# A change to a kernel

A Trainium2 kernel in raw Bass. Each change is traced through the code before it is run; then its result is given, and at the end why.

## The inputs

From the reference program:

~~~python
D_MODEL = 1024
BATCH = 1
SEQ = 256
DEPTH = 1
SB_WIDTH = D_MODEL // 2
SB_HEAD_DIM = 64
SB_HEADS = SB_WIDTH // SB_HEAD_DIM
SB_BLOCK = 128
HGRN_WIDTH = D_MODEL // 2
HGRN_HEAD_DIM = 128
HGRN_HEADS = HGRN_WIDTH // HGRN_HEAD_DIM
HGRN_CHUNK = 64
N_EXPERTS = 32
TOP_K = 4
D_FF = D_MODEL
SWIGLU_ALPHA = 1.702
SWIGLU_LIMIT = 7.0
EXPERT_BLOCK = 128
DEEPNORM_ALPHA = (2 * DEPTH) ** 0.25
DEEPNORM_BETA = (8 * DEPTH) ** -0.25
LN_EPS = 1e-5
RMS_EPS = 1e-6
IN_SPLITS = (SB_WIDTH, SB_WIDTH, SB_WIDTH, HGRN_WIDTH, HGRN_WIDTH, HGRN_WIDTH, HGRN_WIDTH, D_MODEL, D_MODEL)
IN_WIDTH = sum(IN_SPLITS)
D_CONV = D_MODEL
CONV_A_WIDTH = 3
EXPAND = 2
D_INNER = EXPAND * D_MODEL
HEAD_DIM = 64
N_HEADS = D_INNER // HEAD_DIM
N_GROUPS = 4
D_STATE = 128
SSD_CONV_WIDTH = 4
CHUNK = 128
D_XBC = D_INNER + 2 * N_GROUPS * D_STATE
D_FF_2 = 2816
FFN_CONV_WIDTH = 3
N_IN = 2 * D_MODEL + 3 * D_CONV + D_INNER + D_XBC + N_HEADS
EPS = 1e-5
DT_MIN = 1e-3
DT_MAX = 1e-1
def setup_inputs(seed=0):
    out = dict(first_inputs(seed))
    for name, value in second_inputs(seed + 1).items():
        if name != "x":
            out[name + "_2"] = value
    return out
def setup_inputs(seed=0):
    import zlib
    import numpy as np
    out = dict(_drawn_inputs(seed))
    spreads = {}
    factors = {'hgrn_lb_logits': 8.0,
     'hgrn_norm_g': 4.742,
     'router_b': 4.801,
     'expert_b_up': 8.0,
     'expert_b_down': 8.0,
     'ssd_conv_b_2': 4.252,
     'd_skip_2': 8.0,
     'ssd_norm_w_2': 5.812,
     'norm_ffn_w_2': 4.445,
     'ffn_conv_b_2': 6.36,
     'final_norm_w_2': 2.781}
    for name, (base, spread) in spreads.items():
        noise = np.random.default_rng([zlib.crc32(name.encode()), seed]).standard_normal(out[name].shape)
        drawn = base * np.exp(spread * noise) if base else spread * noise
        out[name] = __import__('jax').numpy.asarray(drawn.astype(out[name].dtype))
    for name, factor in factors.items():
        out[name] = (out[name] * factor).astype(out[name].dtype)
    return out
~~~

## The kernel

This version passes the check below. Parts that the changes do not touch are left out, as marked.

~~~python
from collections import namedtuple
from contextlib import ExitStack
import numpy as np
import concourse.bass as bass
from concourse import mybir
from concourse.alu_op_type import AluOpType as ALU
FP32 = mybir.dt.float32
F32R = mybir.dt.float32r
INT32 = mybir.dt.int32
ACT = mybir.ActivationFunctionType
LOG_EXP = "natural_log_exp_and_others"
AX = mybir.AxisListType
P = 128
T = 256
TT = T // P
D = 1024
KD = D // P
# ... lines 18 to 21 left out
N_EXPERTS, TOP_K, SLOTS = 32, 4, 64
EXPERT_UNITS = 6
PASSES = T // SLOTS
# ... lines 25 to 28 left out
SHARED = ["identity", "strict_upper", "causal", "strict_lower", "ones", "mean512", "stack_iota"]
MIXER1 = ["neg_tri", "neg_diag", "neg_ones", "mean128"] + [f"level{h}" for h in HALVES]
def shape_constants():
    a, b = np.arange(P)[:, None], np.arange(P)[None, :]
    c = {
        "identity": a == b,
# ... lines 35 to 51 left out
class Count:
    def __init__(self, eng, sem):
        self.eng, self.sem, self.n = eng, sem, 0
    def add(self, ins):
        ins.then_inc(self.sem, 1)
        self.n += 1
        return self.n
    def wait(self, n=None):
        self.eng.wait_ge(self.sem, self.n if n is None else n)
class Stream:
    def __init__(self, s, sem, name, w_hi, w_lo):
        self.s, self.w_hi, self.w_lo = s, w_hi, w_lo
        self.full = s.raw_full[name]
        self.hi_done = sem(f"{name}_hi_done")
        self.lo_done = sem(f"{name}_lo_done")
        self.gemm_done = sem(f"{name}_gemm_done")
# ... lines 68 to 73 left out
    def hi(self, act, q, s, size, gemms=None):
# ... lines 75 to 77 left out
        act.activation(self.w_hi[:, s, 0:size], self.s.raw[:, s, 0:size], ACT.Copy).then_inc(self.hi_done, 1)
# ... lines 79 to 90 left out
def features_out(pe, bank, w, x, j, kt, first=True, last=True, wait_k=None):
    shared = not (first and last)
    for t in range(2):
        for k in range(kt):
# ... lines 95 to 97 left out
            m = product3(pe, bank[:, t * T:(t + 1) * T], (w[0][:, k, c], w[1][:, k, c]),
                         (x[0][:, k, :], x[1][:, k, :]), first and k == 0 and (t == 0 or not shared), last and k == kt - 1, shared)
# ... lines 100 to 107 left out
def rows_out(pe, banks, w, kt, x_of, first, last, tile_done, unit_done):
    for t in range(TT):
        c = slice(t * P, (t + 1) * P)
        for k in range(kt):
            m = product3(pe, banks[t][:, :], (x_of(0, k)[:, c], x_of(1, k)[:, c]), (w[0][:, k, :], w[1][:, k, :]),
                         first and k == 0, last and k == kt - 1)
# ... lines 114 to 138 left out
def mixer1(nc, A, s, out_dbg=None):
    with ExitStack() as ctx:
        def sb(name, shape, dt=FP32):
            return ctx.enter_context(nc.sbuf_tensor(name, shape, dt))
        sems = []
        def sem(name):
            sems.append(nc.alloc_semaphore(name))
            return sems[-1]
# ... lines 147 to 164 left out
        rw, rb = sb("router_w", [P, KD, N_EXPERTS]), sb("router_b", [P, N_EXPERTS])
        lg = sb("logits", [P, TT, N_EXPERTS])
        rt = sb("route_tmp", [P, TT, 6, N_EXPERTS])
        top, cnt = sb("top8", [P, TT, 8]), sb("route_cols", [P, 16])
        alpha_identity, gate_t = sb("alpha_identity", [P, P]), sb("gate_t", [N_EXPERTS, T])
        def C(name):
            return s.con[:, SHARED.index(name), :] if name in SHARED else con1[:, MIXER1.index(name), :]
# ... lines 172 to 189 left out
        st = Stream(s, sem, "m1", w_hi, w_lo)
        evacuated = [sem(f"m1_evacuated{i}") for i in range(2)]
        x_loaded, con_loaded, con1_loaded, small_loaded, ln_loaded = sem("x_loaded"), sem("con_loaded"), sem("con1_loaded"), sem("small_loaded"), sem("ln_loaded")
        rows_zero, rows_loaded, cols_ready = sem("rows_zero"), sem("rows_loaded"), sem("cols_ready")
        tr_done, tr_hi, tr_free = sem("tr_done"), sem("tr_hi"), sem("tr_free")
        act_own, dve_own = sem("m1_act_own"), sem("m1_dve_own")
        z_mm, z_out, sp_raw, sp_ready, tri_mm, w_sum, w_exp, pv_mm = (sem(n) for n in (
            "z_mm", "z_out", "sp_raw", "sp_ready", "tri_mm", "w_sum", "w_exp", "pv_mm"))
        sb_hi_done, sb_done = sem("sb_hi_done"), sem("sb_done")
        f_ready, lf_ready, q_tanh, e_args, e_ready, qk_ready, lv_mm, lv_tmp, lv_add, cross_out = (sem(n) for n in (
            "f_ready", "lf_ready", "q_tanh", "e_args", "e_ready", "qk_ready", "lv_mm", "lv_tmp", "lv_add", "cross_out"))
        o_mm, o_copy, o_square, ms_mm, rstd_ready, o_gated, hg_hi_done, hg_done = (sem(n) for n in (
            "o_mm", "o_copy", "o_square", "ms_mm", "rstd_ready", "o_gated", "hg_hi_done", "hg_done"))
        sbr_out, hgr_out, merged_hi, merged_done = (sem(n) for n in ("sbr_out", "hgr_out", "merged_hi", "merged_done"))
        bias_loaded, bias_mm, bias_ready = sem("bias_loaded"), sem("bias_mm"), sem("bias_ready")
        out_first, alpha_ready = sem("out_first"), sem("alpha_ready")
        gate_mm, gate_out = sem("gate_mm"), sem("gate_out")
        var_ready, ln_rstd, h_ready, ht_mm, ht_out, lg_mm = (sem(n) for n in (
            "var_ready", "ln_rstd", "h_ready", "ht_mm", "ht_out", "lg_mm"))
        top_ready, ex_ready, mask_ready, pos_mm, g_ready = (sem(n) for n in (
            "top_ready", "ex_ready", "mask_ready", "pos_mm", "g_ready"))
        SEG = {"sq": 0, "sk": 512, "sv": 1024, "hq": 1536, "hf": 2048, "hi": 2560, "hg": 3072, "gate": 3584}
        order = [(n, c) for n in ("sq", "sk", "sv", "hf", "hq", "hi", "hg") for c in (0, 1)]
        order += [("gate", c) for c in range(8)]
# ... lines 214 to 228 left out
        with nc.Block() as block:
# ... lines 230 to 261 left out
            def _(pool):
                pool.memset(s.rows[:, :, :], 0.0).then_inc(rows_zero, 1)
# ... lines 264 to 268 left out
                for name, (tile, r, n) in s.row_map.items():
# ... lines 270 to 275 left out
                    pool.dma_start(s.rows[r:r + n, tile, :], src).then_inc(rows_loaded, 16)
# ... lines 277 to 285 left out
            def _(act):
                own = Count(act, act_own)
                for c in range(4):
                    act.wait_ge(tr_done, c + 1)
                    act.activation(x_hi[:, 2 * c:2 * c + 2, :].rearrange("p a t -> p (a t)"), s.bank[2 + c][:, :], ACT.Copy).then_inc(tr_hi, 1)
# ... lines 291 to 298 left out
                def z_copy(g):
                    for h in range(4):
# ... lines 301 to 303 left out
                        act.activation(z[:, h, :, :].rearrange("p b t -> p (b t)"), s.bank[2 + h][:, 0:384], ACT.Copy).then_inc(z_out, 1)
# ... lines 305 to 317 left out
                def sb_out(g):
                    act.wait_ge(pv_mm, g + 1)
                    act.activation(pair(sb_hi, g), s.bank[6 + g][:, :], ACT.Copy).then_inc(sb_hi_done, 1)
                evac(0, pair(q_t, 0), ACT.Copy, SB_DIM ** -0.5)
                evac(1, pair(q_t, 1), ACT.Copy, SB_DIM ** -0.5)
                evac(2, pair(k_t, 0), ACT.Copy)
                evac(3, pair(k_t, 1), ACT.Copy)
# ... lines 325 to 327 left out
                for c in range(2):
                    evac(4 + c, tok(v_tok, c), ACT.Copy)
                act.wait_ge(tr_done, 4 + 3)
                act.activation(s.cols[:, 0:3, :].rearrange("p a t -> p (a t)"), s.bank[6][:, 0:384], ACT.Copy).then_inc(cols_ready, 1)
# ... lines 332 to 345 left out
                for c in range(2):
                    evac(10 + c, tok(i_tok, c), ACT.Copy)
                sb_out(0)
                sb_out(1)
                for n in range(12, NW):
# ... lines 351 to 355 left out
                    if j == 1:
                        act.wait_ge(lv_mm, 1)
                        act.activation(score[:, :, 1, :], s.bank[2][:, :].rearrange("p (h t) -> p h t", h=4), ACT.Copy).then_inc(cross_out, 1)
                for c in range(2):
                    act.wait_ge(o_mm, c + 1)
                    act.activation(pair(Q4, c), s.bank[6 + c][:, :], ACT.Copy).then_inc(o_copy, 1)
# ... lines 362 to 370 left out
                for h in range(4):
                    act.activation(hg_hi[:, h, :], Q4[:, h, :], ACT.Copy, scale=half_g[:, h:h + 1]).then_inc(hg_hi_done, 1)
                act.wait_ge(bias_mm, 1)
                for gk in range(4):
                    act.activation(s.bias_t[:, :, gk, :], s.bank[4][:, P * gk:P * gk + P].rearrange("p (e c) -> p e c", c=4), ACT.Copy).then_inc(bias_ready, 1)
                split_hi(act, NW + 4)
                for c in range(4):
                    act.wait_ge(hgr_out, c + 1)
                    act.activation(pair(x_hi, c), pair(gates, c), ACT.Copy, scale=0.5).then_inc(merged_hi, 1)
# ... lines 380 to 387 left out
                for c in range(4):
                    act.wait_ge(ht_mm, c + 1)
                    act.activation(hT[:, 4 * (c % 2):4 * (c % 2) + 4, P * (c // 2):P * (c // 2) + P],
                                   s.bank[HT_BANK[c]][:, :].rearrange("p (k t) -> p k t", k=4), ACT.Copy).then_inc(ht_out, 1)
# ... lines 392 to 395 left out
                act.activation(gate_t[:, :], s.bank[1][0:N_EXPERTS, 0:T], ACT.Copy).then_inc(gate_out, 1)
            @block.vector
            def _(dve):
                own = Count(dve, dve_own)
                step = own.add
                def sync_step(ins):
                    own.add(ins)
# ... lines 403 to 405 left out
                step(dve.memset(s.slot[:, :, PASSES * N_EXPERTS:], -1.0))
                dve.wait_ge(con_loaded, 16)
                dve.tensor_scalar(alpha_identity[:, :], C("identity"), DEEPNORM_ALPHA, None, op0=ALU.mult).then_inc(alpha_ready, 1)
# ... lines 409 to 415 left out
                diag = lambda name: C(name).unsqueeze(1).unsqueeze(1).to_broadcast([P, 4, 2, P])
# ... lines 417 to 435 left out
                dve.tensor_copy(s.rows[0:16, 0, :].rearrange("p (a c) -> p a c", a=2),
                                s.dskip[0:16, :].unsqueeze(2).to_broadcast([16, 2, 64])).then_inc(rows_zero, 1)
# ... lines 438 to 471 left out
                for h in range(4):
                    for t in range(TT):
                        c = slice(t * P, (t + 1) * P)
                        step(dve.tensor_tensor_scan(hb[:, h, c], C("ones"), hlf[:, h, c], 0.0, op0=ALU.mult, op1=ALU.add))
# ... lines 476 to 485 left out
                def exponent_args(j):
                    if j == 0:
                        last = hb[:, :, P - 1:P].to_broadcast([P, 4, P])
                        dve.tensor_tensor(E4[:, :, 0:P], last, hb[:, :, 0:P], ALU.subtract).then_inc(e_args, 1)
                        dve.tensor_copy(E4[:, :, P:T], hb[:, :, P:T]).then_inc(e_args, 1)
                    else:
                        h = HALVES[j - 1]
                        (b0, b1), (e0, e1) = halves(b_f, h), halves(E, h)
                        ref = b0[:, :, h - 1:h].to_broadcast([P, 512 // h, h])
# ... lines 495 to 497 left out
                for j in range(10):
# ... lines 499 to 517 left out
                    if 2 <= j:
                        m = j - 1
                        name = f"level{HALVES[m - 1]}" if m < 8 else "identity"
                        mask = C(name).unsqueeze(1).to_broadcast([P, 4, P])
# ... lines 522 to 524 left out
                        for c in range(2):
                            src = s.bank[(2 if m % 2 else 4) + c][:, :].rearrange("p (b t) -> p b t", b=4)
                            if m == 1:
                                for hh in range(2):
                                    ins = dve.tensor_tensor(score[:, 2 * c + hh, 0:3:2, :], src[:, 2 * hh:2 * hh + 2, :], mask[:, 0:2, :], ALU.mult)
                                    if hh:
                                        ins.then_inc(lv_tmp, 1)
                                    else:
                                        step(ins)
# ... lines 534 to 596 left out
                for t in range(TT):
                    thr = top[:, t, TOP_K - 1:TOP_K]
                    step(dve.tensor_scalar(rt[:, t, 1, :], lg[:, t, :], thr, None, op0=ALU.is_gt))
                    step(dve.tensor_scalar(rt[:, t, 2, :], lg[:, t, :], thr, None, op0=ALU.is_equal))
                own.wait()
                for t in range(TT):
                    step(dve.tensor_reduce(cnt[:, 2 + t:3 + t], rt[:, t, 1, :], AX.X, ALU.add))
                    step(dve.tensor_tensor_scan(rt[:, t, 3, :], C("ones")[:, 0:N_EXPERTS], rt[:, t, 2, :], 0.0, op0=ALU.mult, op1=ALU.add))
# ... lines 605 to 626 left out
                for t in range(TT):
                    dve.tensor_scalar(s.gate[:, t, :], rt[:, t, 0, :], cnt[:, 8 + t:9 + t], None, op0=ALU.mult).then_inc(g_ready, 1)
# ... lines 629 to 635 left out
                for b in range(1, PASSES):
                    step(dve.tensor_scalar(cnt[:, 10 + b:11 + b], cnt[:, 10:11], float(SLOTS * b), float(N_EXPERTS), op0=ALU.is_gt, op1=ALU.mult))
                own.wait()
                for t in range(TT):
                    for b in range(PASSES):
                        step(dve.tensor_scalar(s.slot[:, t, N_EXPERTS * b:N_EXPERTS * b + N_EXPERTS], rt[:, t, 5, :], -1.0 - SLOTS * b, None, op0=ALU.add))
# ... lines 642 to 645 left out
                step(dve.tensor_scalar(s.n_steps[0:1, 0:1], cnt[0:1, 15:16], float(N_EXPERTS), None, op0=ALU.add))
                own.wait()
            @block.tensor
            def _(pe):
                pe.wait_ge(con_loaded, 16)
                pe.wait_ge(x_loaded, 16)
                for c in range(4):
                    for i in range(4):
                        k, t = 2 * c + i // 2, i % 2
                        m = pe.transpose(s.bank[2 + c][:, P * i:P * i + P], s.h[:, t, k * P:k * P + P], C("identity"))
# ... lines 656 to 676 left out
                def tri_products(g):
# ... lines 678 to 681 left out
                    for hh in range(4):
                        bank = s.bank[2 + hh]
                        pe.matmul(bank[:, 0:128], lhsT=C("neg_tri"), rhs=spl[:, hh, 0, :], start=True, stop=True)
                        pe.matmul(bank[:, 128:256], lhsT=C("neg_tri"), rhs=spl[:, hh, 1, :], start=True, stop=False)
                        pe.matmul(bank[:, 128:256], lhsT=C("neg_ones"), rhs=spl[:, hh, 2, :], start=False, stop=True)
                        pe.matmul(bank[:, 256:384], lhsT=C("neg_tri"), rhs=spl[:, hh, 2, :], start=True, stop=True).then_inc(tri_mm, 1)
# ... lines 688 to 708 left out
                for i in range(3):
                    pe.transpose(s.bank[6][:, P * i:P * i + P], s.rows[:, i, :], C("identity")).then_inc(tr_done, 1)
# ... lines 711 to 767 left out
                def mean_squares():
                    for c in range(2):
                        pe.wait_ge(o_square, c + 1)
                        pe.matmul(s.bank[2 + c][:, :], lhsT=C("mean128"), rhs=K[:, 512 * c:512 * c + 512], start=True, stop=True).then_inc(ms_mm, 1)
# ... lines 772 to 774 left out
                for gk in range(4):
                    m = pe.transpose(s.bank[4][:, P * gk:P * gk + P], s.bias_rows[:, gk:512:4], C("identity"))
# ... lines 777 to 784 left out
                for u in range(NO_UNITS):
# ... lines 786 to 790 left out
                    rows_out(pe, s.bank[2 * c:2 * c + 2], st.w(n % 3, 4, 512), 4, lambda part, k: merged_part(part, 4 * kh + k),
                             kh == 0, kh == 1, out_first, st.gemm_done)
                pe.wait_ge(bias_ready, 4)
                for c in range(4):
                    t = c // 2
                    pe.wait_ge(h_ready, t + 1)
                    for i in range(4):
                        k = 4 * (c % 2) + i
                        m = pe.transpose(s.bank[HT_BANK[c]][:, P * i:P * i + P], s.h[:, t, k * P:k * P + P], C("identity"))
# ... lines 800 to 804 left out
                m.then_inc(lg_mm, 1)
                pe.wait_ge(alpha_ready, 1)
                for t in range(TT):
                    for c in range(2):
                        pe.matmul(s.bank[ACC + 2 * t + c][:, :], lhsT=alpha_identity[:, :], rhs=s.h[:, t, 512 * c:512 * c + 512], start=True, stop=True)
                pe.wait_ge(mask_ready, 2)
                m0, m1 = rt[:, 0, 1, :], rt[:, 1, 1, :]
                pe.matmul(s.bank[2][:, 0:32], lhsT=C("strict_upper"), rhs=m0, start=True, stop=True)
                pe.matmul(s.bank[2][:, 32:64], lhsT=C("strict_upper"), rhs=m1, start=True, stop=False)
                pe.matmul(s.bank[2][:, 32:64], lhsT=C("ones"), rhs=m0, start=False, stop=True)
                pe.matmul(s.bank[2][:, 64:96], lhsT=C("ones"), rhs=m0, start=True, stop=False)
                pe.matmul(s.bank[2][:, 64:96], lhsT=C("ones"), rhs=m1, start=False, stop=True).then_inc(pos_mm, 1)
                pe.wait_ge(g_ready, 2)
                for t in range(TT):
                    m = pe.transpose(s.bank[1][0:N_EXPERTS, P * t:P * t + P], s.gate[:, t, :], C("identity"))
                m.then_inc(gate_mm, 1)
                pe.wait_ge(gate_out, 1)
                for t in range(TT):
                    for c in range(2):
                        pe.matmul(s.bank[ACC + 2 * t + c][:, :], lhsT=gate_t[:, P * t:P * t + P], rhs=s.b_down[:, 512 * c:512 * c + 512],
                                  start=False, stop=True, skip_group_check=True)
        nc.clear_and_free_semaphores(sems)
        nc.all_engine_barrier()
def experts(nc, A, s):
    UNITS = EXPERT_UNITS
    DVE_STEPS = 5 + 2 * 2
    with ExitStack() as ctx:
        def sb(name, shape, dt=FP32):
            return ctx.enter_context(nc.sbuf_tensor(name, shape, dt))
        sems = []
        def sem(name):
            sems.append(nc.alloc_semaphore(name))
            return sems[-1]
# ... lines 838 to 851 stand in the diff
         gather_mm, gather_out, scatter_mm, scatter_out, y_out, scattered, cleared, bias_now_ready, dve_own) = (sem(n) for n in (
# ... lines 853 to 858 stand in the diff
        ACC = 4
        U, TB = (s.bank[0], s.bank[1]), (s.bank[2], s.bank[3])
        rows = (slice(0, SLOTS), slice(SLOTS, P))
        def n_steps(eng):
            return eng.value_load(s.n_steps[0:1, 0:1], min_val=N_EXPERTS, max_val=PASSES * N_EXPERTS)
        def sync(sp):
            s.load_first(sp, 2)
            n = n_steps(sp)
            with sp.Fori(0, n - 1) as i:
                for u in range(UNITS):
                    sp.wait_ge(unit_mm, i * UNITS + u + 1)
                    load(sp, u, (i + 1) % N_EXPERTS)
            sp.wait_ge(up_out, n * 2)
            for i in range(2):
                s.load_first(sp, i)
        def gpsimd(pool):
            pool.dma_start(ln_gb[:, 0, :], A["ln2_g"][0].partition_broadcast(P)).then_inc(ln_loaded, 16)
# ... lines 876 to 898 stand in the diff
            s.back.hi(act, 0, 0, KD * COLS)
            act.preload_act_table_set(LOG_EXP)
            for t in range(TT):
# ... lines 902 to 930 stand in the diff
                    dve.wait_ge(turned, i * 2 + b + 1)
                    dve.tensor_tensor(both.rearrange("p g k n -> p (g k) n").rearrange("p a (h n) -> p a h n", h=2),
                                      TB[b][:, :].rearrange("p (a h n) -> p a h n", a=4, h=2),
                                      bias_now[:, :, 2 * b:2 * b + 2].unsqueeze(3).to_broadcast([P, 4, 2, SLOTS]), ALU.add).then_inc(bank_t_read, 1)
                    dve.wait_ge(bank_t_read, i * 2 + b + 1)
                    glu, lin = pre[:, b, :, 0, :], pre[:, b, :, 1, :]
                    dve.tensor_scalar(glu, glu, 7.0, None, op0=ALU.min).then_inc(glu_ready, 1)
                    dve.tensor_scalar(lin, lin, 7.0, -7.0, op0=ALU.min, op1=ALU.max).then_inc(dve_own, 1)
                for b in range(2):
                    glu, lin = pre[:, b, :, 0, :], pre[:, b, :, 1, :]
                    g = tanh[:, b, :, :]
                    dve.wait_ge(tanh_ready, i * 2 + b + 1)
                    dve.scalar_tensor_tensor(out=g, in0=g, scalar=1.0, in1=glu, op0=ALU.add, op1=ALU.mult).then_inc(dve_own, 1)
                    dve.wait_ge(dve_own, base + 5 + 2 + b + 1)
                    dve.scalar_tensor_tensor(out=act_t[:, b, :, :, :].rearrange("p g h n -> p g (h n)"), in0=lin, scalar=1.0, in1=g,
                                             op0=ALU.add, op1=ALU.mult).then_inc(act_ready, 1)
                bias_copy(i + 1).then_inc(bias_now_ready, 1)
            own = Count(dve, ln_own)
            norm = LayerNorm(dve, own, s.h, stats, mv, var_ready, ln_rstd, ln_gb[:, 0, :], ln_gb[:, 1, :], h_ready)
            for t in range(TT):
                dve.wait_ge(scattered, t + 1)
                for c in range(2):
                    own.add(dve.bn_stats(stats[:, t, c, :], s.bank[ACC + 2 * t + c][:, :]))
                norm.moments(t)
            dve.wait_ge(ln_loaded, 32)
            for t in range(TT):
                norm.centre(t, [s.bank[ACC + 2 * t + c][:, :] for c in range(2)])
                norm.scale(t)
# ... lines 959 to 970 stand in the diff
                m.then_inc(scatter_mm, 1)
            def scatter_rows(t):
                for c in range(2):
                    m = pe.matmul(s.bank[ACC + 2 * t + c][:, :], lhsT=scatter[rows[c], P * t:P * t + P], rhs=y_rows[rows[c], :],
                                  start=False, stop=True, skip_group_check=True)
                return m
            def up_part(u, b, first, last):
                w = weights[u].rearrange("p (a n) -> p a n", a=2)
                for a in range(2):
                    for half in range(2):
                        c = 2 * b + half
                        m = pe.matmul(U[b][rows[half], :], lhsT=xg[:, 2 * u + a, :], rhs=w[:, a, 512 * c:512 * c + 512],
                                      start=(first and a == 0), stop=(last and a == 1))
                return m
            def turn(b):
                for gk in range(4):
                    m = pe.transpose(TB[b][:, P * gk:P * gk + P], up_rows[:, b, gk:512:4], C("identity"))
                m.then_inc(turned, 1)
            def down_part(b):
                w = weights[4 + b].rearrange("p (c g n) -> p c g n", c=2, g=2)
                for half in range(2):
                    for g in range(2):
                        for c in range(2):
                            m = pe.matmul(U[0][rows[c], :], lhsT=act_t[:, b, g, half, :], rhs=w[:, half, g, 512 * c:512 * c + 512],
# ... lines 995 to 1000 stand in the diff
                pe.wait_ge(gather_out, i + 1)
                pe.wait_ge(full[0], (i + 1) * 16)
# ... lines 1003 to 1011 stand in the diff
                    up_part(u, 1, False, False).then_inc(unit_mm, 1)
                pe.wait_ge(full[3], (i + 1) * 16)
                up_part(3, 0, False, True).then_inc(first_mm, 1)
                up_part(3, 1, False, True).then_inc(unit_mm, 1)
# ... lines 1016 to 1030 stand in the diff
def mixer2(nc, A, s):
    XBC_TAPS, A_TAPS, N_HEADS, N_GROUPS = 4, 3, 32, 4
    with ExitStack() as ctx:
        def sb(name, shape, dt=FP32):
            return ctx.enter_context(nc.sbuf_tensor(name, shape, dt))
        sems = []
        def sem(name):
            sems.append(nc.alloc_semaphore(name))
            return sems[-1]
        u_hi, u_lo = sb("u_hi", [P, KD, T], F32R), sb("u_lo", [P, KD, T], F32R)
        ya_hi, ya_lo = sb("ya_hi", [P, KD, T], F32R), sb("ya_lo", [P, KD, T], F32R)
        bcv = sb("b_c_v", [P, 24, T])
        xbc = sb("x_b_c", [P, 24, T])
        zt = sb("z", [P, 16, T])
        gates = sb("gates_2", [P, 16, T])
        x_tok = bcv[:, 8:24, :].rearrange("p a t -> p (a t)").rearrange("p (t f) -> p t f", t=TT)
        decay = bcv[:, 0:6, :].rearrange("p a t -> p (a t)").rearrange("p (r h b) -> p r h b", r=2, h=2)
        squares = [bcv[:, 6:8, :].rearrange("p a t -> p (a t)"), sb("squares", [P, 2 * T])[:, :]]
        cbm = xbc[:, 16:22, :].rearrange("p a t -> p (a t)").rearrange("p (g n) -> p g n", g=4)
        mv = sb("rms_mv", [P, TT, 3])
        w_dt, dt_bias, a_col = sb("w_dt", [P, KD, N_HEADS]), sb("dt_bias", [P, N_HEADS]), sb("a_log", [P, N_HEADS])
        dt, loga = sb("dt", [P, TT, N_HEADS]), sb("log_a", [P, TT, N_HEADS])
        dt_tmp = sb("dt_tmp", [P, TT, N_HEADS])
        shift = sb("decay_shift", [P, 3, N_HEADS])
        acum_hi, acum_lo = sb("acum_hi", [N_HEADS, T], F32R), sb("acum_lo", [N_HEADS, T], F32R)
        pick = sb("pick_head", [N_HEADS, N_HEADS], F32R)
        rstd = sb("group_rstd", [P, T])
        half_w = sb("half_norm_w", [P, 16])
        C = lambda name: s.con[:, SHARED.index(name), :]
        diag = rstd
        diag = diag[:, :].rearrange("p (t c) -> p t c", t=TT)
        squares_of_h = zt[:, 0:4, :].rearrange("p a t -> p (a t)")
        st = s.back
        evac_sem = [sem(f"m3_evac{i}") for i in range(4)]
        (par_loaded, half_ready, r_ready, diag_ready, ut_mm, ut_hi, ut_lo, dt_mm, dt_raw, dt_ready, acum_mm,
         shift_ready, act_own, dve_own, pool_own) = (sem("m3_" + n) for n in (
            "par_loaded", "half_ready", "r_ready", "diag_ready", "ut_mm", "ut_hi", "ut_lo", "dt_mm", "dt_raw", "dt_ready",
            "acum_mm", "shift_ready", "act_own", "dve_own", "pool_own"))
        tap_done, xbc_ready, cv_ready, conv_a, ya_ready, ya_hi_done, ya_done = (sem("m3_" + n) for n in (
            "tap_done", "xbc_ready", "cv_ready", "conv_a", "ya_ready", "ya_hi_done", "ya_done"))
        (cb_mm, cbm_ready, xt_mm, xtok_ready, row_mm, decay_ready, m_ready, y_mm, y_ready, z_tanh, gated, squared,
         ms_mm, rstd_ready, normed, y_hi, y_done) = (sem("m3_" + n) for n in (
            "cb_mm", "cbm_ready", "xt_mm", "xtok_ready", "row_mm", "decay_ready", "m_ready", "y_mm", "y_ready", "z_tanh",
            "gated", "squared", "ms_mm", "rstd_ready", "normed", "y_hi", "y_done"))
        merged, merged_hi, merged_done, out_first, h_done = (sem("m3_" + n) for n in (
# ... lines 1076 to 1115 left out
        def gpsimd(pool):
# ... lines 1117 to 1129 left out
            for g in range(N_GROUPS):
# ... lines 1131 to 1137 left out
                pool.tensor_tensor(xbc[:, 4 * g:4 * g + 4, :], xbc[:, 4 * g:4 * g + 4, :],
                                   rstd[:, :].unsqueeze(1).to_broadcast([P, 4, T]), ALU.mult).then_inc(normed, 1)
        def scalar(act):
            own = Count(act, act_own)
            split_hi(act, 1)
            for t in range(TT):
# ... lines 1144 to 1148 left out
                act.activation(diag[:, t, :], C("identity"), ACT.Copy, scale=mv[:, t, 2:3]).then_inc(diag_ready, 1)
            for k in range(KD):
                act.wait_ge(ut_mm, k // 2 + 1)
                act.activation(u_hi[:, k, :], s.bank[3 + k // 2][:, T * (k % 2):T * (k % 2) + T], ACT.Copy, scale=s.col("norm_mix_w_2", k)).then_inc(ut_hi, 1)
            split_hi(act, 2)
            own.add(act.activation(pick[:, :], C("identity")[0:N_HEADS, 0:N_HEADS], ACT.Copy))
# ... lines 1155 to 1166 left out
            for n in range(12):
                evac(n, pair(bcv, n), ACT.Copy)
                split_hi(act, n + 3)
            def ya_part(j):
                act.wait_ge(ya_ready, j + 1)
                act.activation(pair(ya_hi, j), pair(bcv, j), ACT.Copy).then_inc(ya_hi_done, 1)
# ... lines 1173 to 1207 left out
            def group_hi(g):
# ... lines 1209 to 1212 left out
                for i in range(4):
                    act.activation(dst[:, 4 * (g % 2) + i, :], xbc[:, 4 * g + i, :], ACT.Copy,
                                   scale=half_w[:, 4 * g + i:4 * g + i + 1]).then_inc(y_hi, 1)
            for n in range(24, 44):
# ... lines 1217 to 1227 left out
                if n == 24:
                    act.wait_ge(acum_mm, 1)
                    for b, scale in ((0, 1.0), (1, -1.0), (2, 1.0)):
                        own.add(act.activation(shift[:, b, :], s.bank[7][:, 32 * b:32 * b + 32], ACT.Copy, scale=scale))
                    own.wait()
                    act.activation(acum_hi[:, :], s.bank[7][0:N_HEADS, P:P + T], ACT.Copy).then_inc(shift_ready, 1)
# ... lines 1234 to 1245 left out
            for n in range(45, 55):
                if n < 51:
                    split_hi(act, n + 3)
                if 48 <= n < 52:
                    act.wait_ge(merged, n - 47)
                    act.activation(pair(ya_hi, n - 48), pair(gates, n - 44), ACT.Copy, scale=0.5).then_inc(merged_hi, 1)
                if n >= 51:
                    split_hi(act, n + 3)
        def vector(dve):
            own = Count(dve, dve_own)
# ... lines 1256 to 1266 left out
            dve.tensor_tensor(dt[:, :, :], s.bank[7][:, 0:64].rearrange("p (t h) -> p t h", t=TT),
                              dt_bias[:, :].unsqueeze(1).to_broadcast([P, TT, N_HEADS]), ALU.add).then_inc(dt_raw, 1)
# ... lines 1269 to 1271 left out
            dve.scalar_tensor_tensor(out=loga[:, :, :], in0=dt[:, :, :], scalar=-1.0, in1=a_col[:, :].unsqueeze(1).to_broadcast([P, TT, N_HEADS]),
# ... lines 1273 to 1275 left out
            def conv_a_part(j):
                dve.wait_ge(cv_ready, 4)
                for d in range(A_TAPS):
                    for i in range(2):
# ... lines 1280 to 1283 left out
                        else:
                            ins = dve.scalar_tensor_tensor(out=o[:, d:T], in0=x[:, 0:T - d], scalar=w, in1=o[:, d:T], op0=ALU.mult, op1=ALU.add)
                            if d == A_TAPS - 1 and i == 1:
                                ins.then_inc(conv_a, 1)
                            else:
                                step(ins)
# ... lines 1290 to 1293 left out
            for n in range(12, 24):
                m = n - 12
                dve.wait_ge(tap_done, 2 * m + 2)
                for d in range(1, XBC_TAPS):
                    for t in range(2):
                        f = 2 * m + t
                        o = xbc[:, f, d:T]
                        ins = dve.scalar_tensor_tensor(out=o, in0=s.bank[n % 3][:, T * t:T * t + T - d], scalar=s.col("ssd_conv_w_2", 24 * (3 - d) + f),
                                                       in1=o, op0=ALU.mult, op1=ALU.add)
                        if d == XBC_TAPS - 1 and t == 1:
                            ins.then_inc(evac_sem[n % 3], 1)
                        else:
                            step(ins)
# ... lines 1307 to 1312 left out
            def masked_cb(g):
# ... lines 1314 to 1316 left out
                step(dve.tensor_tensor(dst[:, 0:P], src[:, 0:P], C("causal"), ALU.mult))
                step(dve.tensor_copy(dst[:, P:T], src[:, P:T]))
                dve.tensor_tensor(dst[:, T:T + P], src[:, T:T + P], C("causal"), ALU.mult).then_inc(cbm_ready, 1)
            def x_tokens(f):
                t, q = f // 4, f % 4
                dve.wait_ge(xt_mm, f + 1)
                dve.tensor_tensor(x_tok[:, t, 512 * q:512 * q + 512].rearrange("p (h d) -> p h d", d=64),
                                  s.bank[3 + f % 4][:, :].rearrange("p (h d) -> p h d", d=64),
                                  dt[:, t, 8 * q:8 * q + 8].unsqueeze(2).to_broadcast([P, 8, 64]), ALU.mult).then_inc(xtok_ready, 1)
            def weigh(p):
                dve.wait_ge(decay_ready, p + 1)
                m = decay[:, p % 2, :, :]
                dve.tensor_tensor(m, m, cbm[:, p // 4, :].unsqueeze(1).to_broadcast([P, 2, 384]), ALU.mult).then_inc(m_ready, 1)
# ... lines 1330 to 1394 left out
        def tensor(pe):
# ... lines 1396 to 1402 left out
            def gemm(q, i, bank, x, first=True, last=True, used=None, wait_k=None):
                pe.wait_ge(st.lo_done, q * 3 + i + 1)
                if first and not (isinstance(used, int) and used == 0):
                    pe.wait_ge(evac_sem[bank], used)
                features_out(pe, s.bank[bank], st.w(i, KD, COLS), x, 0, KD, first, last, wait_k).then_inc(st.gemm_done, 1)
# ... lines 1408 to 1423 left out
            def row_sums(p):
                if p >= 2:
                    pe.wait_ge(decay_ready, p - 1)
                for hh in range(2):
                    h = 2 * p + hh
                    out, head = s.bank[3 + p % 2][:, T * hh:T * hh + T], pick[:, h:h + 1].to_broadcast([N_HEADS, P])
# ... lines 1430 to 1442 left out
            def mean_squares(g):
                pe.wait_ge(squared, 2 * g + 2)
                for i in range(4):
                    m = pe.matmul(s.bank[7][:, 0:T], lhsT=C("mean512"), rhs=squares[i // 2][:, T * (i % 2):T * (i % 2) + T], start=(i == 0), stop=(i == 3))
                m.then_inc(ms_mm, 1)
            for n in range(24, 28):
                unit(n, u)
                if n == 24:
                    pe.wait_ge(dt_ready, 2)
                    pe.matmul(s.bank[7][:, 0:32], lhsT=C("causal"), rhs=loga[:, 0, :], start=True, stop=True)
                    pe.matmul(s.bank[7][:, 32:64], lhsT=C("strict_lower"), rhs=loga[:, 0, :], start=True, stop=True)
                    pe.matmul(s.bank[7][:, 64:96], lhsT=C("causal"), rhs=loga[:, 1, :], start=True, stop=True)
                    for t in range(TT):
                        m = pe.matmul(s.bank[7][0:N_HEADS, P + P * t:2 * P + P * t], lhsT=loga[:, t, :], rhs=C("causal"), start=True, stop=True)
# ... lines 1457 to 1463 left out
                if n in (26, 27):
                    for f in range(4 * (n - 26), 4 * (n - 26) + 4):
# ... lines 1466 to 1469 left out
                        for i in range(4):
                            m = pe.transpose(s.bank[3 + f % 4][:, P * i:P * i + P], xbc[:, 4 * q + i, P * t:P * t + P], C("identity"))
# ... lines 1472 to 1491 left out
            for n in range(48, 52):
                unit(n, u, first=False)
# ... lines 1494 to 1497 left out
            for n in range(52, 56):
                c, kh = O_OUT[n - 52]
                pe.wait_ge(st.lo_done, n + 1)
                rows_out(pe, s.bank[4 + 2 * c:6 + 2 * c], st.w(n % 3, 4, 512), 4, lambda part, k: merged_part(part, 4 * kh + k),
                         kh == 0, kh == 1, out_first, st.gemm_done)
        return Programs(sync, gpsimd, scalar, vector, tensor)
def ffn(nc, A, s):
    D_FF, TAPS = 2816, 3
    KF = D_FF // P
    UP_UNITS, DOWN_K = 2 * D_FF // COLS, (4, 4, 4, 4, 4, 2)
    N_UNITS = UP_UNITS + 2 * len(DOWN_K)
    with ExitStack() as ctx:
        def sb(name, shape, dt=FP32):
            return ctx.enter_context(nc.sbuf_tensor(name, shape, dt))
        sems = []
        def sem(name):
            sems.append(nc.alloc_semaphore(name))
            return sems[-1]
# ... lines 1516 to 1522 left out
        C = lambda name: s.con[:, SHARED.index(name), :]
        st, BASE = s.back, 56
        evac_sem = [sem(f"m4_evac{i}") for i in range(4)]
        (fw_loaded, summed, r_ready, diag_ready, vt_mm, vt_hi, vt_lo, tap_done, h1_ready, p_ready, p_hi_done, out_first,
         act_own, dve_own, weighted, out_ready, stored) = (sem("m4_" + n) for n in (
            "fw_loaded", "summed", "r_ready", "diag_ready", "vt_mm", "vt_hi", "vt_lo", "tap_done", "h1_ready", "p_ready",
            "p_hi_done", "out_first", "act_own", "dve_own", "weighted", "out_ready", "stored"))
        last_scaled = sem("m4_last_scaled")
# ... lines 1531 to 1576 left out
        def scalar(act):
            own = Count(act, act_own)
            act.preload_act_table_set(LOG_EXP)
            for c in range(2):
                for t in range(TT):
                    square_half(act, own, 0, t, c, s.h_done)
                    if c:
                        root_of(act, own, 0, t)
                        act.activation(diag[:, t, :], C("identity"), ACT.Copy, scale=mv[:, t, 4:5]).then_inc(diag_ready, 1)
            for k in range(KD):
                act.wait_ge(vt_mm, k // 2 + 1)
                act.activation(v_hi[:, k, :], s.bank[3 + k // 2][:, T * (k % 2):T * (k % 2) + T], ACT.Copy, scale=s.col("norm_ffn_w_2", k)).then_inc(vt_hi, 1)
            split_hi(act, 2)
            for n in range(UP_UNITS):
# ... lines 1591 to 1599 left out
                else:
# ... lines 1601 to 1603 left out
                    act.activation(pair(p_hi, c), prod[:, c % 2, :, :].rearrange("p a t -> p (a t)"), ACT.Copy).then_inc(p_hi_done, 1)
# ... lines 1605 to 1607 left out
            for c in range(2):
                for t in range(TT):
                    square_half(act, own, 1, t, c, summed)
                    if c:
                        root_of(act, own, 1, t)
                        act.wait_ge(weighted, 2 * c + t + 1)
                        if t == 0:
                            act.activation(result[:, 0, :], result[:, 0, :], ACT.Copy, scale=mv[:, TT, 4:5]).then_inc(out_ready, 1)
                        else:
                            act.activation(half(result, 1, 1), half(result, 1, 1), ACT.Copy, scale=mv[:, TT + 1, 4:5]).then_inc(out_ready, 1)
        def vector(dve):
            own = Count(dve, dve_own)
# ... lines 1620 to 1624 left out
            for n in range(UP_UNITS):
                if n < UP_UNITS // 2:
                    dve.wait_ge(tap_done, 2 * n + 2)
                    for d in range(1, TAPS):
                        for t in range(2):
                            f = 2 * n + t
                            o = h1[:, f, d:T]
                            ins = dve.scalar_tensor_tensor(out=o, in0=s.bank[n % 3][:, T * t:T * t + T - d], scalar=s.col("ffn_conv_w_2", KF * (TAPS - 1 - d) + f),
                                                           in1=o, op0=ALU.mult, op1=ALU.add)
                            if d == TAPS - 1 and t == 1:
                                ins.then_inc(evac_sem[n % 3], 1)
                            else:
                                own.add(ins)
# ... lines 1638 to 1667 left out
        def tensor(pe):
# ... lines 1669 to 1692 left out
            for n in range(UP_UNITS, N_UNITS):
# ... lines 1694 to 1697 left out
                rows_out(pe, s.bank[4 + 2 * c:6 + 2 * c], st.w((BASE + n) % 3, DOWN_K[kk], 512), DOWN_K[kk], lambda part, k: (p_hi, p_lo)[part][:, 4 * kk + k, :],
                         kk == 0, kk == len(DOWN_K) - 1, out_first, st.gemm_done)
        return Programs(sync, gpsimd, scalar, vector, tensor)
def whole_block(nc, A, out):
    with ExitStack() as ctx:
        def sb(name, shape, dt=FP32):
            return ctx.enter_context(nc.sbuf_tensor(name, shape, dt))
# ... lines 1705 to 1709 left out
        s.rows, s.cols = sb("parameter_rows", [P, 3, P]), sb("parameter_cols", [P, 3, P])
# ... lines 1711 to 1713 left out
        s.gate = sb("expert_gates", [P, TT, N_EXPERTS])
        s.slot = sb("expert_slots", [P, TT, PASSES * N_EXPERTS + 1])
# ... lines 1716 to 1728 left out
        def load_expert_unit(sp, u, e):
            if u < 4:
                w = A["expert_w_up"][0].rearrange("e (u p a) n -> e u p (a n)", p=P, a=2)[bass.ds(e, 1), u, :, :]
                sp.dma_start(s.expert_units[u], w.rearrange("o p n -> (o p) n")).then_inc(s.expert_full[u], 16)
            else:
                w = A["expert_w_down"][0].rearrange("e (c p g) n -> e p c (g n)", p=P, g=2)[bass.ds(e, 1), :, 2 * (u - 4):2 * (u - 4) + 2, :]
# ... lines 1735 to 1741 left out
        with nc.sbuf_tensor("expert_weights", [P, 3, KD * 512], FP32) as s.expert_weights, \
                nc.sbuf_tensor("bias_rows", [P, 512], FP32) as s.bias_rows, \
                nc.sbuf_tensor("bias_t", [P, N_EXPERTS, 4, 4], FP32) as s.bias_t, \
                nc.sbuf_tensor("b_down", [N_EXPERTS, D], FP32) as s.b_down:
# ... lines 1746 to 1798 left out
~~~

## The check

Each version is built for the chip and then run in the instruction-level simulator with its race detector on. The run must end, and the outputs must be finite and agree with the reference within bounds. A version can fail by a data race, a semaphore race, a deadlock, NaN or inf, wrong values, a read of memory that it has not written, or a refusal by the build. The simulator fills memory that was never written with NaN and refuses most reads of bytes that still belong to an earlier tile.

## Change 1, to the kernel above

~~~diff
--- before.py
+++ after.py
@@ -838,14 +838,14 @@
         sb("late_units_place", [P, 2, KD * 512])
         bias_t = s.bias_t
         weights, full, load = s.expert_units, s.expert_full, s.load_expert_unit
-        xg = sb("x_gathered", [P, KD, SLOTS])
+        xg, g_rows = sb("x_gathered", [P, KD, SLOTS]), sb("gathered_rows", [P, 512])
         up_rows = sb("up_rows", [P, 2, 512])
         y_rows = sb("y_rows", [P, 512])
         pre, tanh = sb("pre_act", [P, 2, 2, 2, 2 * SLOTS]), sb("tanhs", [P, 2, 2, 2 * SLOTS])
         act_t = sb("activations", [P, 2, 2, 2, SLOTS])
         onehot, scaled = sb("onehot", [P, TT, SLOTS]), sb("onehot_gated", [P, TT, 2, SLOTS])
         scatter = sb("scatter", [P, T])
-        step_cols, bias_now = sb("step_cols", [P, 2, TT]), sb("bias_now", [P, 4, 4])
+        step_cols, bias_now = sb("step_cols", [P, 3, TT]), sb("bias_now", [P, 4, 4])
         ln_gb = sb("ln2_params", [P, 2, D])
         stats, mv = sb("ln2_stats", [P, TT, 2, 6]), sb("ln2_mv", [P, TT, 4])
         (unit_mm, first_mm, up_out, turned, bank_t_read, glu_ready, tanh_ready, act_ready, onehot_ready,
@@ -853,6 +853,7 @@
             "unit_mm", "first_mm", "up_out", "turned", "bank_t_read", "glu_ready", "tanh_ready", "act_ready", "onehot_ready",
             "gather_mm", "gather_out", "scatter_mm", "scatter_out", "y_out", "scattered", "cleared", "bias_now_ready", "m2_dve_own"))
         ln_loaded, ln_own, act_own, var_ready, ln_rstd = (sem(n) for n in ("ln2_loaded", "ln_own", "m2_act_own", "m2_var_ready", "m2_ln_rstd"))
+        rows_out, gather_turned, scaled_ready = sem("rows_out"), sem("gather_turned"), sem("scaled_ready")
         h_ready = s.h_ready
         C = lambda name: s.con[:, SHARED.index(name), :]
         iota = C("stack_iota")[:, SLOTS:P]
@@ -876,23 +877,29 @@
             pool.dma_start(ln_gb[:, 1, :], A["ln2_b"][0].partition_broadcast(P)).then_inc(ln_loaded, 16)
         def scalar(act):
             own = Count(act, act_own)
+            def rows_copy(i):
+                act.wait_ge(gather_mm, i + 1)
+                act.activation(g_rows[:, :], TB[0][:, :], ACT.Copy).then_inc(rows_out, 1)
             def gather_copy(i):
-                act.wait_ge(gather_mm, i + 1)
-                act.activation(xg[:, :, :].rearrange("p k n -> p (k n)"), TB[0][:, :], ACT.Copy).then_inc(gather_out, 1)
+                act.wait_ge(gather_turned, i + 1)
+                act.activation(xg[:, :, :].rearrange("p (c q) n -> p q c n", c=2), TB[0][:, :].rearrange("p (q c n) -> p q c n", q=4, c=2),
+                               ACT.Copy).then_inc(gather_out, 1)
             def half_sigmoid(i, b):
                 act.wait_ge(glu_ready, i * 2 + b + 1)
                 act.activation(tanh[:, b, :, :], pre[:, b, :, 0, :], ACT.Tanh, scale=0.851).then_inc(tanh_ready, 1)
+            rows_copy(0)
             gather_copy(0)
             n = n_steps(act)
             with act.Fori(0, n) as i:
-                act.wait_ge(scatter_mm, i + 1)
-                act.activation(scatter[:, :], TB[1][:, 0:T], ACT.Copy).then_inc(scatter_out, 1)
                 act.wait_ge(first_mm, i + 1)
                 act.activation(up_rows[:, 0, :], U[0][:, :], ACT.Copy).then_inc(up_out, 1)
                 act.wait_ge(unit_mm, i * UNITS + 4)
                 act.activation(up_rows[:, 1, :], U[1][:, :], ACT.Copy).then_inc(up_out, 1)
                 half_sigmoid(i, 0)
                 half_sigmoid(i, 1)
+                rows_copy(i + 1)
+                act.wait_ge(scatter_mm, i + 1)
+                act.activation(scatter[:, :], TB[1][:, 0:T], ACT.Copy).then_inc(scatter_out, 1)
                 gather_copy(i + 1)
                 act.wait_ge(unit_mm, i * UNITS + 6)
                 act.activation(y_rows[:, :], U[0][:, :], ACT.Copy, scale=0.5).then_inc(y_out, 1)
@@ -902,29 +909,37 @@
                 act.wait_ge(var_ready, t + 1)
                 inverse_root(act, own, mv[:, t, 3:4], mv[:, t, 2:3], mv[:, t, 1:2], 1.0, s.eps_ln, ln_rstd)
         def vector(dve):
+            def one_hot(i):
+                dve.tensor_copy(step_cols[:, 0, :], s.slot[:, :, bass.ds(i, 1)].rearrange("p t o -> p (t o)")).then_inc(dve_own, 1)
+            def one_hot_of(t):
+                return dve.tensor_scalar(onehot[:, t, :], iota, step_cols[:, 0, t:t + 1], None, op0=ALU.is_equal)
+            def scaled_one_hot(t):
+                return dve.tensor_scalar(scaled[:, t, :, :], iota.unsqueeze(1).to_broadcast([P, 2, SLOTS]), step_cols[:, 1, t:t + 1],
+                                         step_cols[:, 2, t:t + 1], op0=ALU.is_equal, op1=ALU.mult)
             def one_hots(i, base):
-                own_i = lambda k: dve.wait_ge(dve_own, base + k)
-                dve.tensor_copy(step_cols[:, 0, :], s.slot[:, :, bass.ds(i, 1)].rearrange("p t o -> p (t o)")).then_inc(dve_own, 1)
-                dve.tensor_copy(step_cols[:, 1, :], s.gate[:, :, bass.ds(i % N_EXPERTS, 1)].rearrange("p t o -> p (t o)")).then_inc(dve_own, 1)
-                own_i(2)
-                for t in range(TT):
-                    dve.tensor_scalar(onehot[:, t, :], iota, step_cols[:, 0, t:t + 1], None, op0=ALU.is_equal).then_inc(dve_own, 1)
-                for t in range(TT):
-                    ins = dve.tensor_scalar(scaled[:, t, :, :], iota.unsqueeze(1).to_broadcast([P, 2, SLOTS]), step_cols[:, 0, t:t + 1],
-                                            step_cols[:, 1, t:t + 1], op0=ALU.is_equal, op1=ALU.mult)
-                    ins.then_inc(onehot_ready if t else dve_own, 1)
+                dve.wait_ge(gather_turned, i + 1)
+                one_hot(i + 1)
+                dve.tensor_copy(step_cols[:, 1, :], s.slot[:, :, bass.ds(i, 1)].rearrange("p t o -> p (t o)")).then_inc(dve_own, 1)
+                dve.tensor_copy(step_cols[:, 2, :], s.gate[:, :, bass.ds(i % N_EXPERTS, 1)].rearrange("p t o -> p (t o)")).then_inc(dve_own, 1)
+                dve.wait_ge(dve_own, base + 3)
+                one_hot_of(0).then_inc(dve_own, 1)
+                one_hot_of(1).then_inc(onehot_ready, 1)
+                scaled_one_hot(0).then_inc(dve_own, 1)
+                scaled_one_hot(1).then_inc(scaled_ready, 1)
             def bias_copy(i):
                 return dve.tensor_copy(bias_now[:, :, :].rearrange("p a k -> p (a k)"),
                                        bias_t[:, bass.ds(i % N_EXPERTS, 1), :, :].rearrange("p o a k -> p (o a k)"))
             dve.memset(scatter[:, :], 0.0).then_inc(cleared, 1)
             dve.memset(y_rows[:, :], 0.0).then_inc(y_out, 1)
-            one_hots(0, 0)
+            one_hot(0)
+            dve.wait_ge(dve_own, 1)
+            one_hot_of(0).then_inc(dve_own, 1)
+            one_hot_of(1).then_inc(onehot_ready, 1)
             bias_copy(0).then_inc(bias_now_ready, 1)
             n = n_steps(dve)
             with dve.Fori(0, n) as i:
-                base = i * DVE_STEPS + 5
-                dve.wait_ge(scatter_mm, i + 1)
-                one_hots(i + 1, base)
+                base = i * DVE_STEPS + 2
+                one_hots(i, base)
                 dve.wait_ge(bias_now_ready, i + 1)
                 for b in range(2):
                     both = pre[:, b, :, :, :]
@@ -959,12 +974,16 @@
         def tensor(pe):
             def gather(i):
                 pe.wait_ge(onehot_ready, i + 1)
-                for k in range(KD):
-                    first = 256 * (k // 2) + k % 2
-                    for t in range(TT):
-                        m = pe.matmul(TB[0][:, SLOTS * k:SLOTS * k + SLOTS], lhsT=s.h[:, t, first:256 * (k // 2) + 256:2], rhs=onehot[:, t, :],
-                                      start=(t == 0), stop=(t == 1))
+                for t in range(TT):
+                    for c in range(2):
+                        m = pe.matmul(TB[0][rows[c], :], lhsT=onehot[:, t, :], rhs=s.h[:, t, 512 * c:512 * c + 512], start=(t == 0), stop=(t == 1))
                 m.then_inc(gather_mm, 1)
+            def turn_gather(i):
+                pe.wait_ge(rows_out, i + 1)
+                for q in range(4):
+                    first = 256 * (q // 2) + q % 2
+                    m = pe.transpose(TB[0][:, P * q:P * q + P], g_rows[:, first:256 * (q // 2) + 256:2], C("identity"))
+                m.then_inc(gather_turned, 1)
             def turn_scatter():
                 for t in range(TT):
                     m = pe.transpose(TB[1][:, P * t:P * t + P], scaled[:, t, :, :].rearrange("p a n -> p (a n)"), C("identity"))
@@ -995,6 +1014,7 @@
                                           start=(b + half + g == 0), stop=(b + half + g == 3))
                 m.then_inc(unit_mm, 1)
             gather(0)
+            turn_gather(0)
             pe.wait_ge(cleared, 1)
             n = n_steps(pe)
             with pe.Fori(0, n) as i:
@@ -1003,9 +1023,6 @@
                 up_part(0, 1, True, False)
                 pe.wait_ge(y_out, i + 1)
                 up_part(0, 0, True, False).then_inc(unit_mm, 1)
-                for t in range(TT):
-                    scatter_rows(t)
-                turn_scatter()
                 for u in range(1, 3):
                     pe.wait_ge(full[u], (i + 1) * 16)
                     up_part(u, 0, False, False)
@@ -1016,15 +1033,21 @@
                 pe.wait_ge(up_out, i * 2 + 1)
                 turn(0)
                 pe.wait_ge(up_out, i * 2 + 2)
-                pe.wait_ge(scatter_out, i + 1)
                 turn(1)
                 pe.wait_ge(bank_t_read, i * 2 + 1)
                 gather(i + 1)
+                for t in range(TT):
+                    scatter_rows(t)
+                pe.wait_ge(scaled_ready, i + 1)
+                pe.wait_ge(bank_t_read, i * 2 + 2)
+                turn_scatter()
+                turn_gather(i + 1)
                 for b in range(2):
                     pe.wait_ge(full[4 + b], (i + 1) * 16)
                     pe.wait_ge(act_ready, i * 2 + b + 1)
                     down_part(b)
             pe.wait_ge(y_out, n + 1)
+            pe.wait_ge(scatter_out, n)
             for t in range(TT):
                 scatter_rows(t).then_inc(scattered, 1)
         return Programs(sync, gpsimd, scalar, vector, tensor)
~~~

### Trace

1. Hunks in order.
 - Allocation: adds `g_rows` [P, 512]; `step_cols` grows to 3 columns.
 - Semaphores: adds `rows_out`, `gather_turned`, `scaled_ready`.
 - ACT: adds `rows_copy` (TB[0] to `g_rows`); `gather_copy` waits `gather_turned` and permutes into `xg`; the scatter copy moves after the sigmoids.
 - DVE: the one-hot for step i+1 and the scaled one-hot for step i are split; `base` becomes `i * DVE_STEPS + 2`.
 - PE: `gather` now writes rows, `turn_gather` is new, `scatter_rows` and `turn_scatter` move after `gather(i + 1)`, the in-loop `scatter_out` wait goes, and one is added after the loop.

2. Names and space. `rows_out` now hides the module function inside `experts`. The printed body of `experts` calls no such function; `mixer1`, `mixer2` and `ffn` are separate functions and still see the global. `g_rows` costs 512 × 4 = 2048 bytes per partition and `step_cols` 8 more. The total cannot be formed from the printed lines.

3. Does the gather produce the same `xg`? `TB[0][rows[c], :]` is 64 partitions by 512 fp32, one full bank, from `lhsT=onehot[:, t, :]` [128, 64] and `rhs=s.h[:, t, 512c:...]`. For t = 0, c = 0 starts on quadrants 0-1 and c = 1 on quadrants 2-3. The Trainium skill's PSUM page clears bits per bank and written quadrant, so the second start does not disturb the first group, and t = 1 accumulates on both.
 Transpose q takes columns 256(q//2) + q%2 + 2p, so the output at (p, q, c, n) is feature 512c + 256(q//2) + q%2 + 2p of slot n. The old layout had feature 256(k//2) + k%2 + 2p. With k = 4c + q, k//2 = 2c + q//2 and k%2 = q%2, so they coincide. The view `"p (c q) n -> p q c n"`, c=2, gives k = 4c + q. The bytes match. The strided source is two-dimensional, and PE writes PSUM while ACT reads it: legal.

4. DVE counting. Before the loop: `one_hot(0)` makes `dve_own` 1, `one_hot_of(0)` makes 2; `one_hot_of(1)` goes to `onehot_ready`. Per trip: three column copies, one one-hot, one scaled one-hot, two `lin`, two `g`: 9, equal to `DVE_STEPS = 5 + 2 * 2`.
 Trip 0, base 2: the wait for base + 3 = 5 covers the three copies. The wait `base + 5 + 2 + b + 1` is 10 for b = 0, reached after 3 + 1 + 1 + 2 + 1 = 8 increments, hence after that `g` completes; 11 for b = 1. Trip 1 starts at 11 = 9 + 2. No slip in the count.

5. Is `step_cols`, `onehot` or `scaled` overwritten while still read? Trip i waits `gather_turned >= i + 1`. For i = 0 that follows `gather(0)`, which waited `onehot_ready` 1. For i = 5 it follows `turn_gather(5)` of trip 4, issued on PE after `turn_scatter` (which waited `scaled_ready` 5) and `gather(5)`. Matmuls complete in program order according to the TensorE page, so every reader is finished. `dve.wait_ge(gather_turned, i + 1)` settles it.

6. Which expert does each use? `scaled` in trip i uses slot i and gate `i % N_EXPERTS`; `turn_scatter` in trip i makes the matrix for step i, and y of step i is scattered in trip i + 1 or after the loop. The gather uses slot i + 1; at i = 127 the index is 128, inside the 129-wide `s.slot`, whose last column is memset to -1.

7. Bank 2 (TB[0]) in trip i. PE waits `gather_out` i + 1, so `gather_copy(i)` has read. `turn(0)` writes; DVE reads and raises `bank_t_read` 2i + 1; PE waits that before `gather(i + 1)`. ACT waits `gather_mm` i + 2, copies, raises `rows_out` i + 2; `turn_gather(i + 1)` waits exactly i + 2. ACT then waits `gather_turned` i + 2. The chain has no gap.

8. Bank 3 (TB[1]). `turn(1)` writes, DVE reads at 2i + 2, and `pe.wait_ge(bank_t_read, i * 2 + 2)` precedes `turn_scatter`. ACT reads after `scatter_mm` i + 1. In trip i + 1, may `turn(1)` overwrite before that read ends, now that `scatter_out` is not awaited? The scatter copy precedes `gather_copy(i + 1)` on ACT, a strict FIFO engine, and PE waited `gather_out` i + 2. Beyond FIFO issue, ACT waited `up_out`-producing copies later in its queue too. The printed scheme already leaned on a later instruction's count for an earlier one: `scaled[:, 0]` was counted in `dve_own` while PE waited only `onehot_ready`. This remains the thinnest edge.

9. `scatter` data. `scatter_rows` in trip i reads the matrix and y of step i - 1. y is ordered by `y_out >= i + 1`. The matrix has no wait of its own, but both `gather_out` i + 1 and `y_out` i + 1 come from later ACT instructions. Moreover the y copy is issued after ACT waited `unit_mm` 6 of trip i - 1, long after the scatter copy. At i = 0 both buffers are zeros under `cleared` and the memset's `y_out` 1. Overwrites: ACT writes `scatter` after `scatter_mm` i + 1, behind `scatter_rows` on PE; `y_rows` after `unit_mm` 6i + 6, also behind. The tail waits `y_out` n + 1 and `scatter_out` n, both reached.

10. `xg` and `g_rows` overwrites. `xg` is rewritten after `gather_turned` i + 2, behind all `up_part` calls of trip i. `g_rows` is rewritten after `gather_mm` i + 2, behind `turn_gather(i)`. First reads follow writes through `rows_out` and `gather_out`.

11. Is there a cycle? ACT in trip i: `up_out` twice, the two sigmoids (need DVE, needing only `turn` 0 and 1), then `rows_copy` (needs `gather(i + 1)`, needing `bank_t_read` 2i + 1 and `onehot_ready` i + 2), then scatter copy (needs `scaled_ready` i + 1, `bank_t_read` 2i + 2), then `gather_copy` (needs `turn_gather`, needing `rows_out` already raised). PE then waits `act_ready`, which needs only DVE and tanh. Nothing waits backward. Before the loop, `rows_copy(0)`, `turn_gather(0)`, `gather_copy(0)` follow one another. DVE reaches `onehot_ready` 1 without waiting on PE.

12. Weighing. Layout, counts, bank hand-offs and progress hold on the printed lines. The riskiest new access is the in-loop read of `scatter` and rewrite of TB[1] without `scatter_out`; `pe.wait_ge(gather_out, i + 1)`, raised by a later ACT copy, closes it. Residual doubt is that transitive ordering and the 2 KiB of space. The forecast is a pass.

Verdict before the run: it passes the check (chance of passing: 85 in 100).

### Result

The version passed the check. It also gave the right result on a Trainium2 chip.

## Why change 1 passed

A near version failed with a data race:

~~~text
RaceCondition: Single-core race (core 0)
WRITE(step_cols) without proper synchronization with prior op READ(step_cols) which is DVE instruction #218, but this WRITE is only synchronized with DVE instructions through #217.
Prior Instruction I-3769 : DVE TensorScalarPtr wait:S[m2_dve_own]>=1 out=[dt.float32@onehot_set:[[128, 128], [1, 64]]] in=[dt.float32@shared_constants_set+832:[[896, 128], [1, 64]], dt.float32@step_cols_set:[[6, 128], [1, 1]]] op0=AluOpType.is_equal reverse0=False op1=AluOpType.bypass reverse1=False apply_transpose=False is_tensor_scalar_addr=False is_scalar_tensor_tensor=False is_tensor_tensor_scan=False negate_second_output=False  update:S[m2_dve_own]++1
[cut]
~~~

From that version to this one:

~~~diff
--- before.py
+++ after.py
@@ -918,9 +918,9 @@
                                          step_cols[:, 2, t:t + 1], op0=ALU.is_equal, op1=ALU.mult)
             def one_hots(i, base):
+                dve.wait_ge(gather_turned, i + 1)
                 one_hot(i + 1)
                 dve.tensor_copy(step_cols[:, 1, :], s.slot[:, :, bass.ds(i, 1)].rearrange("p t o -> p (t o)")).then_inc(dve_own, 1)
                 dve.tensor_copy(step_cols[:, 2, :], s.gate[:, :, bass.ds(i % N_EXPERTS, 1)].rearrange("p t o -> p (t o)")).then_inc(dve_own, 1)
                 dve.wait_ge(dve_own, base + 3)
-                dve.wait_ge(gather_turned, i + 1)
                 one_hot_of(0).then_inc(dve_own, 1)
                 one_hot_of(1).then_inc(onehot_ready, 1)
~~~

The place that could most easily have broken is the rewrite of `step_cols` column 0. Before the loop, `one_hot_of(0)` and `one_hot_of(1)` read that column. In trip 0, `one_hot(1)` writes it again on the same engine. The only earlier own wait is `dve.wait_ge(dve_own, 1)`, which covers the copy in `one_hot(0)` and not the two readers.

The passing version puts `dve.wait_ge(gather_turned, i + 1)` first in `one_hots`. `gather_turned` 1 comes from `turn_gather(0)`, after `gather(0)`, which waited `onehot_ready` 1, raised by `one_hot_of(1)`. So the readers are complete.

The near version made this wait after the copies. Its message names I-3769, which waits `m2_dve_own >= 1`, reads `step_cols` at offset 0 and raises `m2_dve_own`: `one_hot_of(0)` before the loop. The unordered write is likely `one_hot(1)` in trip 0. In later trips the waits on `base + 5 + 2 + b + 1` likely cover the readers anyway.

The deciding rule comes from the message: on DVE, a compute instruction's rewrite must be synchronized with an earlier compute instruction's read. The Trainium skill's VectorE page measures stale same-engine read-after-write, not this write-after-read. The near version on a chip: not run.

The trace in hindsight. The forecast was right. Step 5 decided it: it quotes `dve.wait_ge(gather_turned, i + 1)` and follows it to `onehot_ready` 1 and `scaled_ready` 5, both correct on recount. Its closing appeal to matmul order covers `onehot` and `scaled`; the readers of `step_cols` are DVE instructions, covered by those two waits.

Two false steps. Step 8 says that ACT waited for the `up_out`-producing copies; ACT runs those copies, and it is PE that waits `up_out` before `turn(1)`, so the ordering still holds. The other is step 11, "needing only `turn` 0 and 1". DVE also waits `gather_turned` i + 1 and `bias_now_ready` i + 1 before `glu_ready`; both are raised before trip i needs them, so no cycle follows.

Step 12 names `scatter` as the riskiest access and passes over the `step_cols` rewrite. The result settles the two doubts left in step 12: the transitive ordering behind `gather_out`, for this checker, and the 2 KiB of space, whose total rested on left-out lines.

To carry over. When a loop's first trip rewrites a scalar column that DVE instructions before the loop read, find the wait before the write that covers those readers, on the same engine too; a wait placed after the write does not.
